# A change to a kernel

A Trainium2 kernel in raw Bass. Each change is traced through the code before it is run; then its result is given, and at the end why.

## The inputs

From the reference program:

~~~python
D_MODEL = 1024
BATCH = 1
SEQ = 1024
DEPTH = 1
ATTN_HEADS = 8
ATTN_HEAD_DIM = 64
ATTN_V_DIM = 2 * ATTN_HEAD_DIM
ATTN_WIDTH = ATTN_HEADS * 2 * ATTN_HEAD_DIM
Q_BLOCK = 128
CONV_WIDTH = 512
CONV_K = 3
POOL_WINDOWS = (2, 4, 8, 16)
POOL_GROUP = 128
POOL_WIDTH = POOL_GROUP * len(POOL_WINDOWS)
N_BRANCH = 3
D_FF = -(-8 * D_MODEL // (3 * 256)) * 256
EPS = 1e-6
OFF_Q = 0
OFF_K = OFF_Q + ATTN_WIDTH
OFF_V = OFF_K + ATTN_WIDTH
OFF_CB = OFF_V + ATTN_WIDTH
OFF_CC = OFF_CB + CONV_WIDTH
OFF_CH = OFF_CC + CONV_WIDTH
OFF_POOL = OFF_CH + CONV_WIDTH
OFF_GATE = OFF_POOL + POOL_WIDTH
IN_COLS = OFF_GATE + N_BRANCH * D_MODEL
kernel_name = "hybrid_diffattn_conv_pool_gated"
_drawn_inputs = setup_inputs
def setup_inputs(seed: int = 0) -> dict:
    key = jax.random.key(seed)
    ks = jax.random.split(key, 24)
    f32 = jnp.float32
    nrm = lambda k, shape, fan_in: jax.random.normal(k, shape, f32) * fan_in ** -0.5
    gain = lambda k, shape: 1.0 + 0.02 * jax.random.normal(k, shape, f32)
    L, D = DEPTH, D_MODEL
    return {
        "x": jax.random.normal(ks[0], (BATCH, SEQ, D), f32),
        "g_pre_mix": gain(ks[1], (L, D)),
        "w_in": nrm(ks[2], (L, D, IN_COLS), D),
        "b_gate": 0.02 * jax.random.normal(ks[3], (L, N_BRANCH * D), f32),
        "lambda_q1": 0.1 * jax.random.normal(ks[4], (L, ATTN_HEAD_DIM), f32),
        "lambda_k1": 0.1 * jax.random.normal(ks[5], (L, ATTN_HEAD_DIM), f32),
        "lambda_q2": 0.1 * jax.random.normal(ks[6], (L, ATTN_HEAD_DIM), f32),
        "lambda_k2": 0.1 * jax.random.normal(ks[7], (L, ATTN_HEAD_DIM), f32),
        "subln_g": gain(ks[8], (L, ATTN_V_DIM)),
        "w_attn_proj": nrm(ks[9], (L, ATTN_WIDTH, D), ATTN_WIDTH),
        "conv_w": nrm(ks[10], (L, CONV_K, CONV_WIDTH), CONV_K),
        "w_conv_proj": nrm(ks[11], (L, CONV_WIDTH, D), CONV_WIDTH),
        "pool_w": nrm(ks[12], (L, len(POOL_WINDOWS), POOL_GROUP, POOL_GROUP), POOL_GROUP),
        "pool_scale": 1.0 + 0.1 * jax.random.normal(ks[13], (L, POOL_WIDTH), f32),
        "w_pool_proj": nrm(ks[14], (L, POOL_WIDTH, D), POOL_WIDTH),
        "w_out": nrm(ks[15], (L, D, D), D),
        "g_post_mix": gain(ks[16], (L, D)),
        "g_pre_ffn": gain(ks[17], (L, D)),
        "w_gate_up": nrm(ks[18], (L, D, 2 * D_FF), D),
        "w_down": nrm(ks[19], (L, D_FF, D), D_FF),
        "g_post_ffn": gain(ks[20], (L, D)),
    }
def setup_inputs(seed=0):
    import zlib
    import numpy as np
    out = dict(_drawn_inputs(seed))
    spreads = {}
    factors = {'b_gate': 8.0,
     'lambda_k1': 4.161,
     'lambda_q2': 4.429,
     'subln_g': 6.254,
     'g_post_mix': 3.472,
     'g_pre_ffn': 3.462,
     'g_post_ffn': 18.538,
     'pool_scale': 2.692}
    for name, (base, spread) in spreads.items():
        noise = np.random.default_rng([zlib.crc32(name.encode()), seed]).standard_normal(out[name].shape)
        drawn = base * np.exp(spread * noise) if base else spread * noise
        out[name] = __import__('jax').numpy.asarray(drawn.astype(out[name].dtype))
    for name, factor in factors.items():
        out[name] = (out[name] * factor).astype(out[name].dtype)
    return out
~~~

## The kernel

This version passes the check below. Parts that the changes do not touch are left out, as marked.

~~~python
import math
from contextlib import ExitStack, contextmanager
import concourse.bass as bass
from concourse import mybir
F32 = mybir.dt.float32
F32R = mybir.dt.float32r
ALU = mybir.AluOpType
ACT = mybir.ActivationFunctionType
AX_X = mybir.AxisListType.X
P = 128
HALF = 512
EPS = 1e-6
MASKED = -1e30
WINDOWS = (2, 4, 8, 16)
HH, LL = 0, 1
PASSES = ((HH, HH), (HH, LL), (LL, HH))
class Count:
    def __init__(self):
        self.first, self.step, self.turn = 0, 0, 0
    def at(self, plus=0):
        v = self.first + plus
        return self.turn * self.step + v if self.step else v
    def slot(self, ring, plus=0):
        assert self.step % ring == 0
        return (self.first + plus) % ring
    def rounds(self, ring, plus=0):
        v = (self.first + plus) // ring
        return self.turn * (self.step // ring) + v if self.step else v
    def next(self, by=1):
        self.first += by
@contextmanager
def turns(eng, n, advance):
    before = {c: c.first for c in advance}
    with eng.Fori(0, n) as turn:
        for c, step in advance.items():
            c.step, c.turn = step, turn
        yield turn
        for c, step in advance.items():
            assert c.first - before[c] == step, (c.first - before[c], step)
            c.first, c.step, c.turn = before[c] + n * step, 0, 0
def wait_for(eng, sem, value):
    if not isinstance(value, int) or value > 0:
        eng.wait_ge(sem, value)
def wait_apart(eng, passed, sem, value):
    wait_for(eng, sem, value)
    if not isinstance(value, int):
        eng.sem_inc(passed, 1)
def build(nc, x, g_pre_mix, w_in, b_gate, lambda_q1, lambda_k1, lambda_q2, lambda_k2, subln_g,
          w_attn_proj, conv_w, w_conv_proj, pool_w, pool_scale, w_pool_proj, w_out, g_post_mix,
          g_pre_ffn, w_gate_up, w_down, g_post_ffn, out):
    _, S, D = x.shape
    HD = lambda_q1.shape[1]
    HV = 2 * HD
    HEADS = w_attn_proj.shape[1] // HV
    CW = conv_w.shape[2]
    CT = CW // P
    KT = D // P
    TT = S // P
    FF = w_down.shape[1]
    FT = FF // P
    FC = FT // 2
    LAMBDA_INIT = 0.8 - 0.6 * math.exp(-0.3 * 0)
    assert S == D == 2 * HALF and KT == TT == HEADS == 8 and HV == P and CT == len(WINDOWS) == 4 and FC == 11
    OFF_Q, OFF_K, OFF_V = 0, D, 2 * D
# ... lines 65 to 71 stand in the diff
            return ctx.enter_context(nc.semaphore(name))
        BASE = 16512
        R1 = BASE
        R2 = R1 + 65536
        R2B = R2 + 32768
        RF = R2 + 65536
        RRAW = RF + 32768
        RRING = RRAW + 8192
        RT = RRING + 16384
        RM = RT + 4096
        RC = RM + 4 * 4096 + 32
        consts_at = [RC]
        def at(name, shape, dt, offset):
            return nc.alloc_sbuf_tensor_at(name, shape, dt, offset=offset)
        def const(name, shape, dt=F32):
            size = math.prod(shape[1:]) * 4
            t = at(name, shape, dt, consts_at[0])
            consts_at[0] += (size + 31) // 32 * 32
# ... lines 90 to 97 stand in the diff
        vh = at("vh", [P, 2, 2, TT, HV], F32R, R2 + 32768)
        pt = at("pt", [P, 2, 2, TT, P], F32R, R2 + 49152)
        ya = at("ya", [P, 2, HEADS, S], F32R, R2)
# ... lines 101 to 109 left out
        hn = at("hn", [P, 2, KT, S], F32R, R2)
# ... lines 111 to 117 left out
        v_raw = at("v_raw", [P, TT, HV], F32, RF + 24576)
        y_row = at("y_row", [P, 2, HV], F32, RF + 28672)
        junk_o = at("junk_o", [P, HV], F32, RF + 28672 + 1024)
# ... lines 121 to 127 stand in the diff
        ring = at("ring", [P, 2, 2, 1024], F32R, RRING)
        y_out = at("y_out", [P, 2, 2, S], F32R, RM)
        gate = at("gate", [P, 2, S], F32, RM)
# ... lines 131 to 136 left out
        g_pre_ffn_b = at("g_pre_ffn_b", [P, D], F32, RM + 4096)
        x1 = at("x1", [P, 2, D], F32, RM + 8192)
        row = at("row", [P, D], F32, RT)
# ... lines 140 to 147 stand in the diff
        conv_k = const("conv_k", [P, 3, CT])
        scale_p = const("scale_p", [P, CT])
        over_t = const("over_t", [P, 16])
# ... lines 151 to 166 left out
        ps = ctx.enter_context(nc.psum_tensor("ps", [P, 8, 512], F32))
        TB = (4, 5)
        U_BANK, PROJ_BANK = 6, 7
        def proj_bank(first, part):
            return (U_BANK, PROJ_BANK)[part % 2] if first else PROJ_BANK
# ... lines 172 to 177 stand in the diff
        groups_done = sem("groups_done")
        evacuated = [sem(f"evacuated{i}") for i in range(4)]
        tr_done = [sem(f"tr_done{i}") for i in range(2)]
        tr_free = [sem(f"tr_free{i}") for i in range(2)]
        tr_hi = sem("tr_hi")
# ... lines 183 to 189 left out
        sp_passed, act_passed, pool_passed = sem("sp_passed"), sem("act_passed"), sem("pool_passed")
        pool_step, dve_step = sem("pool_step"), sem("dve_step")
# ... lines 192 to 202 left out
        d_ready, d_hi, d_lo = sem("d_ready"), sem("d_hi"), sem("d_lo")
        yp_hi, yc_hi, yc_lo = sem("yp_hi"), sem("yc_hi"), sem("yc_lo")
        merged_ready = sem("merged_ready")
# ... lines 206 to 217 stand in the diff
            return raw_first[:, m, :] if m < 4 else raw[:, m - 4, :] if m < 6 else raw_last[:, m - 6, :]
        def wait_evacuated(eng, g, plus=0):
            eng.wait_ge(evacuated[g.slot(4, plus)], g.rounds(4, plus + 4))
        block = ctx.enter_context(nc.Block())
        @block.sync
        def _(sp):
            n = Count()
            def load(src, cols=P):
                slot = n.slot(2)
                wait_apart(sp, sp_passed, w_lo, n.at(-1))
                dst = raw[:, slot, :]
                if cols:
                    dst = dst.rearrange("p (k c) -> p k c", c=cols)[:, 0:src.shape[1], :]
                sp.dma_start(dst, src).then_inc(raw_landed[slot], 16)
                n.next()
            def tile_of(w, first, cols=P):
                return w[0].rearrange("(k p) c -> p k c", p=P)[:, :, bass.ds(first, cols)]
# ... lines 235 to 271 left out
            load(tile_of(w_pool_proj, 0, 2 * P), 2 * P)
            for m2 in range(KT // 2):
                if m2 < KT // 2 - 1:
# ... lines 275 to 295 stand in the diff
            sp.wait_ge(out_stored, 16 * TT)
        @block.gpsimd
        def _(pool):
            x_h = x[0]
            step, g = Count(), Count()
            def did(ins):
                ins.then_inc(pool_step, 1)
                step.next()
                pool.wait_ge(pool_step, step.at())
# ... lines 305 to 410 left out
            def residual(b, i, last=False):
                wait_apart(pool, pool_passed, squared, tile.at(TT + 1))
                rstd_of(b, 1)
                pool.wait_ge(x1_ready, tile.at(1))
                pool.dma_start(x1_dram[bass.ds(i * P, P), :], x1[:, b, :]).then_inc(x1_stored[b], 16)
                wait_apart(pool, pool_passed, x1_squared, tile.at(1))
                rstd_of(b, 2)
                if not last:
                    pool.wait_ge(x1_stored[b], tile.rounds(2, 2) * 16)
                    pool.wait_ge(hn_rows, tile.at(1))
                    pool.dma_start(x1[:, b, :], x_h[bass.ds((i + 2) * P, P), :]).then_inc(x_landed[b], 16)
                tile.next()
            with turns(pool, (TT - 2) // 2, {tile: 2, step: 4}) as it:
                residual(0, it * 2)
# ... lines 425 to 439 stand in the diff
                wait_for(pool, out_ready, i - 1)
                rstd_of(i % 2, 3)
        @block.scalar
        def _(act):
# ... lines 444 to 446 left out
            def copy(dst, src, **kw):
                return act.activation(dst, src, ACT.Copy, **kw)
            def split(dst, elems=1024, cols=0, free=None):
                slot = n.slot(2)
                act.wait_ge(raw_landed[slot], n.rounds(2, 2 - KT) * 16)
                if free:
                    wait_for(act, *free)
                src = raw[:, slot, 0:elems]
                copy(dst, src.rearrange("p (k c) -> p k c", c=cols) if cols else src).then_inc(w_hi, 1)
                n.next()
# ... lines 457 to 459 left out
            def split_next():
                split_ring((groups_done, g.at()))
# ... lines 462 to 690 left out
            def residual(b, i, first=False, last=False):
# ... lines 692 to 694 left out
                bank = g.slot(4)
# ... lines 696 to 716 left out
            hn_hi(TT - 1)
            def silu_half(half):
                act.wait_ge(groups_done, g.at(1))
# ... lines 720 to 759 stand in the diff
                    g.next()
                wait_for(act, rstd_ready, 3 * TT + i - 1)
                act.wait_ge(squared, 2 * TT + i)
# ... lines 763 to 765 left out
        def _(dve):
# ... lines 767 to 769 left out
            def did(ins):
                ins.then_inc(dve_step, 1)
                step.next()
                dve.wait_ge(dve_step, step.at())
            def lo(dst, src, hi):
                return dve.tensor_tensor(dst, src, hi.bitcast(F32), ALU.subtract)
            def split(buf, elems=1024, cols=0):
                slot = n.slot(2)
                dve.wait_ge(w_hi, n.at(1))
                src = raw[:, slot, 0:elems]
                lo(buf(LL), src.rearrange("p (k c) -> p k c", c=cols) if cols else src, buf(HH)).then_inc(w_lo, 1)
                n.next()
            def split_next():
                slot = r.slot(2)
                split(lambda s: ring[:, slot, s, :])
                r.next()
# ... lines 786 to 832 left out
            def proj_lo_of(par, which, half, first=False):
                dve.wait_ge(proj_hi, p.at(1))
                buf, s = (kt, qt)[which], slice(HALF * half, HALF * (half + 1))
# ... lines 836 to 852 left out
            def masked(i):
                dve.wait_ge(scores_done, t.at(1))
                block = ps[:, i // 4:i // 4 + 3:2, P * (i % 4):P * (i % 4 + 1)]
# ... lines 856 to 999 left out
            with turns(dve, KT // 4, {n: 6, r: 6, g: 16}) as it:
                for j in range(2):
# ... lines 1002 to 1005 left out
                    for i in range(2):
                        for half in range(2):
                            dve.wait_ge(groups_done, g.at(1))
                            bank = g.slot(4)
# ... lines 1010 to 1048 left out
            def residual(b, i, first=False, last=False):
# ... lines 1050 to 1054 left out
                for half in range(2):
                    s = slice(HALF * half, HALF * (half + 1))
                    dve.scalar_tensor_tensor(row[:, s], ps[:, g.slot(4), :], rstd[:, b, 1:2], g_post_mix_b[:, s],
                                             ALU.mult, ALU.mult).then_inc(evacuated[g.slot(4)], 1)
# ... lines 1059 to 1061 left out
                dve.wait_ge(x_landed[b], tile.rounds(2, TT) * 16)
                dve.tensor_tensor(x1[:, b, :], x1[:, b, :], row[:, :], ALU.add).then_inc(x1_ready, 1)
# ... lines 1064 to 1069 left out
                dve.scalar_tensor_tensor(row[:, :], x1[:, b, :], rstd[:, b, 2:3], g_pre_ffn_b[:, :],
                                         ALU.mult, ALU.mult).then_inc(hn_rows, 1)
# ... lines 1072 to 1075 left out
            with turns(dve, (TT - 2) // 2, {r: 2, g: 4, tile: 2, trs: 4}) as it:
                residual(1, it * 2 + 1)
                residual(0, it * 2 + 2)
# ... lines 1079 to 1138 stand in the diff
                    dve.wait_ge(groups_done, g.at(1))
                    f = ff_sum[:, i, HALF * half:HALF * (half + 1)]
                    dve.tensor_tensor(f, f, ps[:, g.slot(4), :], ALU.add).then_inc(evacuated[g.slot(4)], 1)
                    g.next()
                if i == 0:
                    dve.wait_ge(g3_landed, 16)
                    dve.wait_ge(x1_landed, 16 * TT)
# ... lines 1146 to 1149 left out
        def _(pe):
            n, r, g, p = Count(), Count(), Count(), Count()
            tr = [Count(), Count()]
            def job_weights():
                pe.wait_ge(w_lo, n.at(1))
                n.next()
            def group(operands, weights=None, midway=None):
                bank = g.slot(4)
# ... lines 1158 to 1174 left out
            def job(moving, cols=P, blocks=KT, order=None):
                job_weights()
                slot = r.slot(2)
                w = ring[:, slot].rearrange("p s (k c) -> p s k c", c=cols)
                for m, half in order or [(m, half) for m in range(cols // P) for half in range(2)]:
                    group((w[:, a, k, P * m:P * (m + 1)], moving[:, b, k, HALF * half:HALF * (half + 1)])
                          for k in range(blocks) for a, b in PASSES)
                r.next()
# ... lines 1183 to 1256 left out
            def step_of(par, i, lag=0, first=False, last=False):
# ... lines 1258 to 1264 left out
                if lag < 2 and not (first and i < 1):
                    before = (i - 1) % TT
                    diff_transposed(before)
                    newer = (1, before // 4)
# ... lines 1269 to 1347 left out
            pe.wait_ge(w_lo, n.at())
# ... lines 1349 to 1362 left out
            gate_or_up(1, 0, midway=hn_transposed)
            for b in range(2):
                pe.wait_ge(tr_free[b], tr[b].at())
# ... lines 1366 to 1406 stand in the diff
                last.then_inc(groups_done, 1)
                g.next()
            down((1, 0), 0, first=2)
# ... lines 1410 to 1413 left out
def kernel(**inputs):
# ... lines 1415 to 1424 left out
    shape = arrays["in_x_dram"].shape
# ... lines 1426 to 1429 left out
~~~

## The check

Each version is built for the chip and then run in the instruction-level simulator with its race detector on. The run must end, and the outputs must be finite and agree with the reference within bounds. A version can fail by a data race, a semaphore race, a deadlock, NaN or inf, wrong values, a read of memory that it has not written, or a refusal by the build. The simulator fills memory that was never written with NaN and refuses most reads of bytes that still belong to an earlier tile.

## Change 1, to the kernel above

~~~diff
--- before.py
+++ after.py
@@ -65,7 +65,7 @@
     OFF_CB = 3 * D
     OFF_CC, OFF_CH, OFF_POOL = OFF_CB + CW, OFF_CB + 2 * CW, OFF_CB + 3 * CW
     OFF_GATE = OFF_POOL + len(WINDOWS) * P
-    GROUPS = 2 * TT + 4 * (KT - 1) + 4 * 4 + 6 * CT + 4 * KT + 4 * KT + 2 * TT + 8 * FC + 2 * TT * (FC - 1)
+    GROUPS = 2 * TT + 4 * (KT - 1) + 4 * 4 + 6 * CT + 4 * KT + 4 * KT + 2 * TT + 8 + 2 * TT * (FC - 1)
     ctx = ExitStack()
     with ctx:
         def sem(name):
@@ -90,8 +90,11 @@
             return t
         xn = at("xn", [P, 2, KT, S], F32R, R1)
         w_o = at("w_o", [P, 2, KT, D], F32R, R1)
-        ff_sum = at("ff_sum", [P, TT, D], F32, R1)
-        hf = at("hf", [P, 2, 2, 2, S], F32R, R1 + 32768)
+        S_AT = {3: R1, 2: R1 + 16384, 1: R1 + 32768, 4: R1 + 49152}
+        s_op = {j: at(f"s_op{j}", [P, 2, 4, HALF], F32R, S_AT[j]) for j in S_AT}
+        s_raw = {j: at(f"s_raw{j}", [P, 2, 4, HALF], F32, S_AT[j]) for j in S_AT}
+        w_d = at("w_d", [P, 2, 2, 2, D], F32R, R1)
+        ff_sum = at("ff_sum", [P, TT, D], F32, R1 + 32768)
         w_v = at("w_v", [P, 2, KT, D], F32R, R2)
         qt = at("qt", [P, 2, 2, S], F32R, R2)
         kt = at("kt", [P, 2, 2, S], F32R, R2 + 16384)
@@ -121,7 +124,16 @@
         u_lo = at("u_lo", [P, HV], F32, RF + 28672 + 1536)
         u_row = at("u_row", [P, 2, HV], F32, RF + 28672 + 2048)
         merged = at("merged", [P, KT, S], F32, RF)
-        w_d = at("w_d", [P, 2, 2, 2, D], F32R, RF)
+        T_SLOTS = ("T3", "B11", "B21", "T2", "T4", "B22", "T1")
+        t_op = {name: at(f"t_op_{name}", [P, 2, 4, P], F32R, RF + 4096 * j if j < 6 else RT)
+                for j, name in enumerate(T_SLOTS)}
+        pair = [at(f"pair{b}", [P, KT, 2 * P], F32, (RF + 24576, RRAW)[b]) for b in range(2)]
+        raw_down = at("raw_down", [P, 2, 1024], F32, RF + 24576)
+        b1_copy = at("b1_copy", [P, HALF], F32, RRING)
+        a1_copy = at("a1_copy", [P, HALF], F32, RRING + 2048)
+        a2_copy = at("a2_copy", [P, HALF], F32, RRING + 4096)
+        up_sum = at("up_sum", [P, HALF], F32, RRING + 6144)
+        hf_out = at("hf_out", [P, 2, S], F32, RRING + 8192)
         raw_first = at("raw_first", [P, KT // 2, 1024], F32, RM)
         raw_last = at("raw_last", [P, KT // 4, 1024], F32, RRING)
         raw = at("raw", [P, 2, 1024], F32, RRAW)
@@ -140,8 +152,11 @@
         silu = at("silu", [P, S], F32, RM)
         hf_raw = at("hf_raw", [P, S], F32, RM + 4096)
         g_post_ffn_b = at("g_post_ffn_b", [P, D], F32, RM)
-        x1_again = at("x1_again", [P, TT, D], F32, R2)
-        out_t = at("out_t", [P, TT, D], F32, R2B)
+        gated_ff = at("gated_ff", [P, 2, S], F32, RM)
+        t_raw = {name: at(f"t_raw_{name}", [P, 4, P], F32, RM + 8192 + 2048 * j)
+                 for j, name in enumerate(("T1", "T2", "T3", "T4"))}
+        x1_again = at("x1_again", [P, 2, KT, S], F32, R2)
+        out_t = at("out_t", [P, TT, D], F32, RF)
         ident = const("ident", [P, P])
         mask = const("mask", [P, 2, P])
         bias_g = const("bias_g", [P, 3 * KT])
@@ -172,6 +187,7 @@
         v_dram = nc.dram_tensor("v_scratch", (S, D), F32).ap()
         y_dram = nc.dram_tensor("y_scratch", (HEADS, P, 2 * S), F32).ap()
         x1_dram = nc.dram_tensor("x1_scratch", (S, D), F32).ap()
+        hf_dram = nc.dram_tensor("hf_scratch", (FF, S), F32).ap()
         raw_landed = [sem(f"raw_landed{i}") for i in range(2)]
         first_landed = [sem(f"first_landed{i}") for i in range(KT)]
         w_hi, w_lo = sem("w_hi"), sem("w_lo")
@@ -206,12 +222,39 @@
         m_hi, m_lo = sem("m_hi"), sem("m_lo")
         x1_ready, x1_squared, hn_rows = sem("x1_ready"), sem("x1_squared"), sem("hn_rows")
         x1_stored = [sem(f"x1_stored{i}") for i in range(2)]
-        hf_hi, hf_lo = sem("hf_hi"), sem("hf_lo")
-        sum_zero = sem("sum_zero")
+        s_added, s_summed, s_hi, s_lo = sem("s_added"), sem("s_summed"), sem("s_hi"), sem("s_lo")
+        pair_landed = [sem(f"pair_landed{b}") for b in range(2)]
+        t_summed, t_hi, t_lo = sem("t_summed"), sem("t_hi"), sem("t_lo")
+        products_done, copied, combined = sem("products_done"), sem("copied"), sem("combined")
+        last_gate_read = sem("last_gate_read")
+        silu_ready, hidden_ready = sem("silu_ready"), sem("hidden_ready")
+        first_ready, first_stored = sem("first_ready"), sem("first_stored")
+        hf_stored = [sem(f"hf_stored{i}") for i in range(4)]
         out_ready = sem("out_ready")
         out_stored = sem("out_stored")
         x1_landed = sem("x1_landed")
         C_ORDER = [((0, 0), (0, 1), (1, 0), (1, 1))] * (KT // 2 - 1) + [((0, 0), (1, 0), (0, 1), (1, 1))]
+        QUADS = 2 * (FC - 1)
+        BANKS = ((4, 5, 6), (7, 0, 1))
+        T_AT = {"T3": 1, "B11": 2, "B21": 3, "T2": 4, "T4": 5, "T1": 6, "B22": 7}
+        G_FFN = 2 * TT + 4 * (KT - 1) + 4 * 4 + 6 * CT + 4 * KT + 4 * KT + 2 * TT
+        def after(first, name):
+            if first:
+                return {"P7": 1, "P1": 2, "P2": 3, "P6": 4, "P4": 5, "P5": 6}[name]
+            return {"P7": 1, "P1": 2, "P3 before": 3, "P2": 4, "P6": 5, "P4": 6, "P5": 7}[name]
+        def corner(tile, name):
+            k, c = int(name[1]) - 1, int(name[2]) - 1
+            return tile[:, 4 * k:4 * k + 4, P * c:P * (c + 1)]
+        def hidden_part(c, half):
+            return hf_out[:, c, HALF * half:HALF * (half + 1)]
+        def gated_part(c, half):
+            return gated_ff[:, c, HALF * half:HALF * (half + 1)]
+        def hf_tile(par, s, f):
+            return hn[:, s, 4 * par + 2 * f:4 * par + 2 * f + 2, HALF:S]
+        def hf_tokens(par, s, f, i):
+            return hn[:, s, 4 * par + 2 * f + i // 4, HALF + P * (i % 4):HALF + P * (i % 4 + 1)]
+        def x1_tile(i):
+            return x1_again[:, i // 4, 2 * (i % 4):2 * (i % 4) + 2, 0:HALF]
         def v_part(m):
             return slice(2 * (m % 4), 2 * (m % 4) + 2), slice(HALF * (m // 4), HALF * (m // 4) + HALF)
         def first_tile(m):
@@ -275,21 +318,45 @@
                     load(tile_of(w_pool_proj, 2 * P * (m2 + 1), 2 * P), 2 * P)
                 for i in range(2):
                     load(tile_of(w_out, P * (2 * m2 + i)))
-            def ffn_chunk(c, last=False):
-                load(tile_of(w_gate_up, c * (2 * P) + FF))
-                load(tile_of(w_gate_up, c * (2 * P) + P))
-                load(tile_of(w_gate_up, c * (2 * P) + (P + FF)))
-                if not last:
-                    load(tile_of(w_gate_up, (c + 1) * (2 * P)))
+            load(tile_of(w_gate_up, 0))
+            load(tile_of(w_gate_up, FF))
+            quad = Count()
+            def load_pair(b, first, col):
+                if not first:
+                    wait_apart(sp, sp_passed, t_lo, quad.at(-1) * 7)
+                sp.dma_start(pair[b][:, :, :], tile_of(w_gate_up, col, 2 * P)).then_inc(pair_landed[b], 16)
+                quad.next()
+            sp.wait_ge(m_lo, TT)
+            load_pair(0, True, 2 * P)
+            load(tile_of(w_gate_up, P))
+            load(tile_of(w_gate_up, P + FF))
+            sp.wait_ge(w_lo, n.at())
+            load_pair(1, True, 2 * P + FF)
+            with turns(sp, FC - 2, {quad: 2}) as it:
+                load_pair(0, False, it * (2 * P) + 4 * P)
+                load_pair(1, False, it * (2 * P) + (4 * P + FF))
+            def load_down(src):
+                slot = n.slot(2)
+                wait_apart(sp, sp_passed, w_lo, n.at(-1))
+                sp.dma_start(raw_down[:, slot, :], src).then_inc(raw_landed[slot], 16)
+                n.next()
+            stored = Count()
+            def down_chunk(c):
                 for f in range(2):
-                    load(w_down[0, bass.ds(c * (2 * P) + P * f, P), :], 0)
-            load(tile_of(w_gate_up, 0))
-            ffn_chunk(0)
-            with turns(sp, (FC - 3) // 2, {n: 12}) as it:
-                ffn_chunk(it * 2 + 1)
-                ffn_chunk(it * 2 + 2)
-            ffn_chunk(FC - 2)
-            ffn_chunk(FC - 1, last=True)
+                    load_down(w_down[0, bass.ds(c * (2 * P) + P * f, P), :])
+                for b in range(4):
+                    wait_apart(sp, sp_passed, hf_stored[b], stored.at(1) * 16)
+                stored.next()
+                for f in range(2):
+                    load_down(hf_dram[bass.ds(c * (2 * P) + P * f, P), :])
+            sp.wait_ge(t_lo, 7 * (QUADS - 1))
+            for f in range(2):
+                load_down(w_down[0, P * f:P * (f + 1), :])
+            sp.wait_ge(first_stored, 32)
+            for f in range(2):
+                load_down(hf_dram[P * f:P * (f + 1), :])
+            with turns(sp, FC - 1, {n: 4, stored: 1}) as it:
+                down_chunk(it + 1)
             for i in range(TT):
                 sp.wait_ge(out_ready, i + 1)
                 sp.dma_start(out[0, P * i:P * (i + 1), :], out_t[:, i, :]).then_inc(out_stored, 16)
@@ -425,15 +492,36 @@
                 residual(1, it * 2 + 1)
             residual(0, TT - 2, last=True)
             residual(1, TT - 1, last=True)
-            pool.wait_ge(tr_free[0], TT + HEADS * TT + TT)
-            for i in range(TT):
-                pool.memset(ff_sum[:, i, :], 0.0).then_inc(sum_zero, 1)
+            pool.wait_ge(groups_done, G_FFN)
+            pool.wait_ge(tr_free[0], TT + HEADS * TT + 4)
+            pool.wait_ge(tr_free[1], TT + HEADS * (TT + TT // 2) + 4)
+            def whole(dst, kh, half):
+                s = slice(HALF * half, HALF * (half + 1))
+                pool.tensor_tensor(dst, hn[:, HH, 4 * kh:4 * kh + 4, s].bitcast(F32),
+                                   hn[:, LL, 4 * kh:4 * kh + 4, s].bitcast(F32), ALU.add).then_inc(s_added, 1)
+            whole(s_raw[2][:, HH], 0, 0)
+            whole(s_raw[4][:, HH], 1, 0)
+            pool.wait_ge(tr_free[1], TT + HEADS * (TT + TT // 2) + TT)
+            whole(s_raw[1][:, HH], 1, 1)
+            pool.wait_ge(s_summed, 3)
+            pool.wait_ge(s_added, 2)
+            pool.tensor_tensor(s_raw[4][:, LL], s_raw[4][:, HH], s_raw[2][:, LL], ALU.subtract).then_inc(s_added, 1)
             for b in range(2):
                 pool.wait_ge(x1_stored[b], 16 * TT // 2)
+            for f in range(2):
+                pool.wait_ge(first_ready, 2 * f + 2)
+                pool.dma_start(hf_dram[P * f:P * (f + 1), :], hf_raw[:, :]).then_inc(first_stored, 16)
+            hidden = Count()
+            with turns(pool, FC - 1, {hidden: 4}) as it:
+                for c, half in ((0, 0), (0, 1), (1, 1), (1, 0)):
+                    wait_apart(pool, pool_passed, hidden_ready, hidden.at(1))
+                    pool.dma_start(hf_dram[bass.ds(it * (2 * P) + (2 * P + P * c), P), HALF * half:HALF * (half + 1)],
+                                   hidden_part(c, half)).then_inc(hf_stored[2 * c + half], 16)
+                    hidden.next()
             pool.wait_ge(groups_done, GROUPS - 2 * TT)
             for i in range(TT):
-                pool.dma_start(x1_again[:, i, :], x1_dram[P * i:P * (i + 1), :]).then_inc(x1_landed, 16)
-            pool.wait_ge(hf_lo, 2 * FT)
+                pool.dma_start(x1_tile(i), x1_dram[P * i:P * (i + 1), :].rearrange("p (a c) -> p a c", a=2))\
+                    .then_inc(x1_landed, 16)
             pool.dma_start(g_post_ffn_b[:, :], g_post_ffn[0, :].partition_broadcast(P)).then_inc(g3_landed, 16)
             for i in range(TT):
                 pool.wait_ge(squared, 2 * TT + i + 1)
@@ -720,40 +808,122 @@
                 act.activation(silu[:, HALF * half:HALF * (half + 1)], ps[:, g.slot(4), :], ACT.Silu)\
                     .then_inc(evacuated[g.slot(4)], 1)
                 g.next()
-            def take_hf(par, f, half):
-                wait_evacuated(act, g)
-                s = slice(HALF * half, HALF * (half + 1))
-                copy(hf[:, par, HH, f, s], hf_raw[:, s]).then_inc(hf_hi, 1)
-                g.next()
-            def ffn_chunk(par, first=False, last=False):
+            pr, quad, chunk = Count(), Count(), Count()
+            sums_n = Count()
+            def t_hi_of(name, b, summed=False):
+                if summed:
+                    act.wait_ge(t_summed, sums_n.at(1))
+                    sums_n.next()
+                    src = t_raw[name][:, :, :]
+                else:
+                    src = corner(pair[b], name)
+                copy(t_op[name][:, HH], src).then_inc(t_hi, 1)
+            def bank_copy(dst, bank):
+                copy(dst[:, :], ps[:, bank, :]).then_inc(copied, 1)
+            def silu_of(c, half, src=None):
+                part = gated_part(c, half)
+                return act.activation(part, part if src is None else src, ACT.Silu)
+            def ff_quad(kind, first=False, last=False):
+                alpha, beta, gamma = BANKS[kind]
+                act.wait_ge(products_done, pr.at(after(first, "P7")))
+                wait_for(act, combined, quad.at() * 3)
+                bank_copy(b1_copy, beta)
+                t_hi_of("T1", kind, True)
+                if kind == 1:
+                    silu_of(1, 1).then_inc(silu_ready, 1)
+                act.wait_ge(products_done, pr.at(after(first, "P1")))
+                bank_copy(a1_copy, alpha)
+                if not first:
+                    act.wait_ge(products_done, pr.at(after(first, "P3 before")))
+                t_hi_of("B22", kind)
+                if kind == 1:
+                    wait_for(act, hidden_ready, chunk.at() * 4)
+                    silu_of(1, 0, ps[:, BANKS[0][0], :]).then_inc(last_gate_read, 1)
+                if not last:
+                    t_hi_of("T3", 1 - kind, True)
+                    act.wait_ge(pair_landed[1 - kind], quad.rounds(2, 3) * 16)
+                    t_hi_of("B11", 1 - kind)
+                act.wait_ge(products_done, pr.at(after(first, "P6")))
+                bank_copy(a2_copy, alpha)
+                if not last:
+                    t_hi_of("B21", 1 - kind)
+                else:
+                    for f in range(2):
+                        split_down(w_d[:, 0, HH, f, :])
+                if kind == 0:
+                    act.wait_ge(combined, quad.at() * 3 + 1)
+                    silu_of(0, 0).then_inc(silu_ready, 1)
+                if not last:
+                    t_hi_of("T2", 1 - kind, True)
+                act.wait_ge(products_done, pr.at(after(first, "P4")))
+                if not last:
+                    t_hi_of("T4", 1 - kind, True)
+                else:
+                    for f in range(2):
+                        split_down(hf_tile(0, HH, f))
+                if kind == 0:
+                    act.wait_ge(combined, quad.at() * 3 + 2)
+                    silu_of(0, 1).then_inc(silu_ready, 1)
+                else:
+                    chunk.next()
+                pr.next(6 if first else 7)
+                quad.next()
+            def split_down(dst, free=None):
+                slot = n.slot(2)
+                act.wait_ge(raw_landed[slot], n.rounds(2, 2 - KT) * 16)
+                if free:
+                    wait_for(act, *free)
+                src = raw_down[:, slot, :]
+                copy(dst, src if len(dst.shape) == 2 else src.rearrange("p (a c) -> p a c", a=2)).then_inc(w_hi, 1)
+                n.next()
+            def s_hi_of(kept):
+                copy(s_op[kept][:, HH], s_raw[kept][:, LL]).then_inc(s_hi, 1)
+            for half in range(2):
+                wait_evacuated(act, g, half - 2)
+            silu_half(0)
+            g.next()
+            act.wait_ge(s_summed, 1)
+            s_hi_of(3)
+            silu_half(1)
+            split_next()
+            g.next()
+            act.wait_ge(s_summed, 2)
+            s_hi_of(1)
+            split_next()
+            act.wait_ge(s_summed, 3)
+            s_hi_of(2)
+            act.wait_ge(pair_landed[0], 16)
+            t_hi_of("T3", 0, True)
+            t_hi_of("B11", 0)
+            act.wait_ge(s_added, 4)
+            s_hi_of(4)
+            for half in range(2):
+                wait_evacuated(act, g, half - 2)
+            for half in range(2):
+                silu_half(half)
+            t_hi_of("B21", 0)
+            t_hi_of("T2", 0, True)
+            t_hi_of("T4", 0, True)
+            g.next(2)
+            ff_quad(0, first=True)
+            ff_quad(1)
+            with turns(act, FC - 3, {pr: 14, quad: 2, chunk: 1, sums_n: 8}):
+                for kind in range(2):
+                    ff_quad(kind)
+            ff_quad(0)
+            ff_quad(1, last=True)
+            def prepare(par, free):
                 for f in range(2):
-                    if not first or f == 1:
-                        split_next()
-                    for half in range(2):
-                        wait_evacuated(act, g, half - 2)
-                    if first and f == 0:
-                        for half in range(2):
-                            silu_half(half)
-                            if half == 1:
-                                split_next()
-                            take_hf(par, f, half)
-                        continue
-                    for half in range(2):
-                        silu_half(half)
-                    if f == 0 or not last:
-                        split_next()
-                    for half in range(2):
-                        if f == 1:
-                            split(w_d[:, par, HH, half, :], free=(groups_done, g.at()))
-                        take_hf(par, f, half)
-            ffn_chunk(0, first=True)
-            with turns(act, (FC - 3) // 2, {n: 12, r: 8, g: 48}):
-                for par in (1, 0):
-                    ffn_chunk(par)
-                    g.next(16)
-            ffn_chunk(1)
-            g.next(16)
-            ffn_chunk(0, last=True)
+                    split_down(w_d[:, par, HH, f, :], free)
+                for f in range(2):
+                    split_down(hf_tile(par, HH, f), free)
+            prepare(1, (products_done, 7 * QUADS))
+            g.next(2 * TT)
+            with turns(act, (FC - 3) // 2, {n: 8, g: 4 * TT}):
+                for par in (0, 1):
+                    prepare(par, (groups_done, g.at()))
+                    g.next(2 * TT)
+            prepare(0, (groups_done, g.at()))
             for i in range(TT):
                 for half in range(2):
                     wait_evacuated(act, g)
@@ -1079,60 +1249,175 @@
             split_next()
             residual(1, TT - 1, last=True)
             hn_lo(TT - 1)
-            u = Count()
             def hidden(half, newer):
                 wait_evacuated(dve, g, -newer)
                 dve.wait_ge(groups_done, g.at(1))
-                wait_for(dve, hf_hi, u.at(half - 1))
                 s = slice(HALF * half, HALF * (half + 1))
                 dve.tensor_tensor(hf_raw[:, s], silu[:, s], ps[:, g.slot(4), :], ALU.mult)\
                     .then_inc(evacuated[g.slot(4)], 1)
                 g.next()
-            def ffn_chunk(par, first=False, last=False):
-                for f in range(2):
-                    if not first or f == 1:
-                        split_next()
-                    if first and f == 0:
-                        for half in range(2):
-                            g.next()
-                            if half == 1:
-                                split_next()
-                            hidden(half, 1)
-                    else:
-                        g.next(2)
-                        if f == 0 or not last:
-                            split_next()
-                        for half in range(2):
-                            if f == 1:
-                                split(lambda s: w_d[:, par, s, half, :])
-                            hidden(half, 2)
-                    for half in range(2):
-                        dve.wait_ge(hf_hi, u.at(half + 1))
-                        s = slice(HALF * half, HALF * (half + 1))
-                        lo(hf[:, par, LL, f, s], hf_raw[:, s], hf[:, par, HH, f, s]).then_inc(hf_lo, 1)
-                    u.next(2)
-            def add_down():
+            pr, quad, chunk = Count(), Count(), Count()
+            sums_n, t_n = Count(), Count()
+            def t_sum(name, b):
+                if name in ("T2", "T4"):
+                    dve.wait_ge(t_summed, sums_n.at())
+                in0, in1, op = {"T3": (corner(pair[b], "B22"), corner(pair[b], "B12"), ALU.subtract),
+                                "T2": (t_raw["T3"][:, :, :], corner(pair[b], "B11"), ALU.add),
+                                "T4": (corner(pair[b], "B21"), t_raw["T2"][:, :, :], ALU.subtract),
+                                "T1": (corner(pair[b], "B12"), corner(pair[b], "B11"), ALU.subtract)}[name]
+                dve.tensor_tensor(t_raw[name][:, :, :], in0, in1, op).then_inc(t_summed, 1)
+                sums_n.next()
+            def t_lo_of(name, b):
+                dve.wait_ge(t_hi, t_n.at(1))
+                src = t_raw[name][:, :, :] if name in t_raw else corner(pair[b], name)
+                lo(t_op[name][:, LL], src, t_op[name][:, HH]).then_inc(t_lo, 1)
+                t_n.next()
+            def combine(kind, c, half, bank, kept, n_copy, n_combined):
+                dve.wait_ge(copied, quad.at() * 3 + n_copy)
+                if kind == 0:
+                    dve.tensor_tensor(gated_part(c, half), ps[:, bank, :], kept[:, :], ALU.add).then_inc(combined, 1)
+                    return
+                wait_for(dve, hidden_ready, chunk.at() * 4 + (n_combined - 1))
+                dve.tensor_tensor(up_sum[:, :], ps[:, bank, :], kept[:, :], ALU.add).then_inc(combined, 1)
+                dve.wait_ge(combined, quad.at() * 3 + n_combined)
+                wait_for(dve, hf_stored[2 * c + half], chunk.at() * 16)
+                dve.wait_ge(silu_ready, chunk.at() * 3 + n_combined)
+                dve.tensor_tensor(hidden_part(c, half), up_sum[:, :], gated_part(c, half), ALU.mult)\
+                    .then_inc(hidden_ready, 1)
+            def last_up(product):
+                dve.wait_ge(products_done, product)
+                dve.wait_ge(last_gate_read, chunk.at())
+                wait_for(dve, hf_stored[2], chunk.at(-1) * 16)
+                dve.tensor_tensor(hidden_part(1, 0), ps[:, BANKS[1][0], :], gated_part(1, 0), ALU.mult)\
+                    .then_inc(hidden_ready, 1)
+            def ff_quad(kind, first=False, last=False):
+                alpha, beta, gamma = BANKS[kind]
+                t_lo_of("T1", kind)
+                if not last:
+                    dve.wait_ge(pair_landed[1 - kind], quad.rounds(2, 3) * 16)
+                    t_sum("T3", 1 - kind)
+                t_lo_of("B22", kind)
+                if not last:
+                    t_lo_of("T3", 1 - kind)
+                if kind == 0 and not first:
+                    last_up(pr.at(after(first, "P3 before")))
+                if first:
+                    dve.wait_ge(first_stored, 32)
+                dve.wait_ge(products_done, pr.at(after(first, "P2")))
+                combine(kind, 0, 0, gamma, a1_copy, 2, 1)
+                if not last:
+                    t_sum("T2", 1 - kind)
+                    t_lo_of("B11", 1 - kind)
+                    t_lo_of("B21", 1 - kind)
+                    t_sum("T4", 1 - kind)
+                    t_lo_of("T2", 1 - kind)
+                else:
+                    split_down(lambda s: w_d[:, 0, s, 0, :])
+                    split_down(lambda s: w_d[:, 0, s, 1, :])
+                dve.wait_ge(products_done, pr.at(after(first, "P4")))
+                combine(kind, 0, 1, beta, a2_copy, 3, 2)
+                if not last:
+                    t_sum("T1", 1 - kind)
+                    t_lo_of("T4", 1 - kind)
+                else:
+                    split_down(lambda s: hf_tile(0, s, 0))
+                dve.wait_ge(products_done, pr.at(after(first, "P5")))
+                combine(kind, 1, 1, alpha, b1_copy, 1, 3)
+                if last:
+                    split_down(lambda s: hf_tile(0, s, 1))
+                if kind == 1:
+                    chunk.next()
+                pr.next(6 if first else 7)
+                quad.next()
+            def split_down(buf):
+                slot = n.slot(2)
+                dve.wait_ge(w_hi, n.at(1))
+                src, dst = raw_down[:, slot, :], buf(LL)
+                lo(dst, src if len(dst.shape) == 2 else src.rearrange("p (a c) -> p a c", a=2), buf(HH))\
+                    .then_inc(w_lo, 1)
+                n.next()
+            def s_lo_of(kept, n_hi):
+                dve.wait_ge(s_hi, n_hi)
+                lo(s_op[kept][:, LL], s_raw[kept][:, LL], s_op[kept][:, HH]).then_inc(s_lo, 1)
+            g.next()
+            dve.wait_ge(groups_done, G_FFN)
+            dve.wait_ge(tr_free[0], TT + HEADS * TT + TT)
+            did(dve.tensor_tensor(s_raw[1][:, LL], hn[:, HH, 0:4, HALF:S].bitcast(F32),
+                                  hn[:, LL, 0:4, HALF:S].bitcast(F32), ALU.add))
+            dve.wait_ge(s_added, 1)
+            dve.tensor_tensor(s_raw[3][:, LL], s_raw[2][:, HH], s_raw[1][:, LL], ALU.subtract).then_inc(s_summed, 1)
+            dve.wait_ge(s_summed, 1)
+            dve.wait_ge(s_added, 3)
+            dve.tensor_tensor(s_raw[1][:, LL], s_raw[1][:, LL], s_raw[1][:, HH], ALU.add).then_inc(s_summed, 1)
+            hidden(0, 1)
+            split_next()
+            dve.wait_ge(s_summed, 2)
+            dve.tensor_tensor(s_raw[2][:, LL], s_raw[1][:, LL], s_raw[2][:, HH], ALU.subtract).then_inc(s_summed, 1)
+            s_lo_of(3, 1)
+            g.next()
+            hidden(1, 1)
+            wait_evacuated(dve, g, -1)
+            dve.sem_inc(first_ready, 2)
+            split_next()
+            dve.wait_ge(pair_landed[0], 16)
+            for b in range(2):
+                dve.wait_ge(x1_stored[b], 16 * TT // 2)
+            t_sum("T3", 0)
+            t_sum("T2", 0)
+            t_sum("T4", 0)
+            t_sum("T1", 0)
+            s_lo_of(1, 2)
+            dve.wait_ge(s_added, 4)
+            s_lo_of(2, 3)
+            t_lo_of("T3", 0)
+            t_lo_of("B11", 0)
+            s_lo_of(4, 4)
+            g.next(2)
+            dve.wait_ge(first_stored, 16)
+            hidden(0, 2)
+            t_lo_of("B21", 0)
+            t_lo_of("T2", 0)
+            t_lo_of("T4", 0)
+            hidden(1, 2)
+            for half in range(2):
+                wait_evacuated(dve, g, half - 2)
+            dve.sem_inc(first_ready, 2)
+            ff_quad(0, first=True)
+            ff_quad(1)
+            with turns(dve, FC - 3, {pr: 14, quad: 2, chunk: 1, sums_n: 8, t_n: 14}):
+                for kind in range(2):
+                    ff_quad(kind)
+            ff_quad(0)
+            ff_quad(1, last=True)
+            last_up(7 * QUADS)
+            def prepared(par, part):
+                split_down((lambda s: w_d[:, par, s, part, :]) if part < 2 else (lambda s: hf_tile(par, s, part - 2)))
+            def add_down(par, first=False):
                 for i in range(TT):
                     for half in range(2):
                         dve.wait_ge(groups_done, g.at(1))
                         f = ff_sum[:, i, HALF * half:HALF * (half + 1)]
-                        dve.tensor_tensor(f, f, ps[:, g.slot(4), :], ALU.add).then_inc(evacuated[g.slot(4)], 1)
+                        if first:
+                            done = dve.tensor_copy(f, ps[:, g.slot(4), :])
+                        else:
+                            done = dve.tensor_tensor(f, f, ps[:, g.slot(4), :], ALU.add)
+                        done.then_inc(evacuated[g.slot(4)], 1)
                         g.next()
-            ffn_chunk(0, first=True)
-            dve.wait_ge(sum_zero, TT)
-            with turns(dve, (FC - 3) // 2, {n: 12, r: 8, g: 48, u: 8}):
+                    if i % 2 == 0:
+                        prepared(1 - par, i // 2)
+            add_down(0, first=True)
+            with turns(dve, (FC - 3) // 2, {n: 8, g: 4 * TT}):
                 for par in (1, 0):
-                    ffn_chunk(par)
-                    add_down()
-            ffn_chunk(1)
-            add_down()
-            ffn_chunk(0, last=True)
+                    add_down(par)
+            for part in range(4):
+                prepared(0, part)
             def finish(i):
                 b = i % 2
                 dve.wait_ge(rstd_ready, 3 * TT + i + 1)
                 did(dve.scalar_tensor_tensor(ff_sum[:, i, :], ff_sum[:, i, :], rstd[:, b, 3:4], g_post_ffn_b[:, :],
                                              ALU.mult, ALU.mult))
-                dve.tensor_tensor(out_t[:, i, :], x1_again[:, i, :], ff_sum[:, i, :], ALU.add)\
+                dve.tensor_tensor(out_t[:, i, :].rearrange("p (a c) -> p a c", a=2), x1_tile(i),
+                                  ff_sum[:, i, :].rearrange("p (a c) -> p a c", a=2), ALU.add)\
                     .then_inc(out_ready, 1)
             for i in range(TT):
                 for half in range(2):
@@ -1366,41 +1651,86 @@
             gate_or_up(0, 1)
             gate_or_up(1, 1)
             r.next(2)
-            u = Count()
-            def ffn_chunk(first=False):
+            for _ in range(2):
+                job(hn)
+            pr, quad, chunk = Count(), Count(), Count()
+            def a_block(half, kh):
+                return lambda s, k: hn[:, s, 4 * kh + k, HALF * half:HALF * (half + 1)]
+            def s_block(j):
+                return lambda s, k: s_op[j][:, s, k, :]
+            def product(bank, name, block, opens=False):
+                for k in range(4):
+                    for a, b in PASSES:
+                        last = pe.matmul(ps[:, bank, :], t_op[name][:, a, k, :], block(b, k),
+                                         start=opens and (k, a, b) == (0, HH, HH),
+                                         stop=(k, a, b) == (3, LL, HH), skip_group_check=True)
+                last.then_inc(products_done, 1)
+            def third(alpha):
+                pe.wait_ge(t_lo, quad.at() * 7)
+                pe.wait_ge(combined, quad.at() * 3)
+                product(alpha, "B22", s_block(4))
+            def ff_quad(kind, first=False):
+                alpha, beta, gamma = BANKS[kind]
+                pe.wait_ge(t_lo, quad.at() * 7 + T_AT["T3"])
+                product(beta, "T3", s_block(3), opens=True)
+                pe.wait_ge(t_lo, quad.at() * 7 + T_AT["B11"])
+                if kind == 0:
+                    wait_for(pe, last_gate_read, chunk.at())
+                else:
+                    wait_for(pe, hidden_ready, chunk.at() * 4)
+                product(alpha, "B11", a_block(0, 0), opens=True)
                 if not first:
-                    job(hn)
-                    n.next(2)
-                    job(hn)
-                for _ in range(2):
-                    job(hn)
-                u.next(4)
+                    if first is None:
+                        pe.wait_ge(s_lo, 4)
+                    third(BANKS[1 - kind][0])
+                pe.wait_ge(t_lo, quad.at() * 7 + T_AT["B21"])
+                product(gamma, "B21", a_block(0, 1), opens=True)
+                pe.wait_ge(t_lo, quad.at() * 7 + T_AT["T2"])
+                if first:
+                    pe.wait_ge(s_lo, 3)
+                pe.wait_ge(copied, quad.at() * 3 + 2)
+                product(alpha, "T2", s_block(2))
+                pe.wait_ge(t_lo, quad.at() * 7 + T_AT["T4"])
+                product(beta, "T4", a_block(1, 1))
+                pe.wait_ge(t_lo, quad.at() * 7 + T_AT["T1"])
+                pe.wait_ge(copied, quad.at() * 3 + 3)
+                product(alpha, "T1", s_block(1))
+                quad.next()
+                if kind == 1:
+                    chunk.next()
+            pe.wait_ge(s_lo, 1)
+            ff_quad(0, first=True)
+            for j in range(4):
+                wait_evacuated(pe, g, j - 4)
+            ff_quad(1, first=None)
+            with turns(pe, FC - 2, {quad: 2, chunk: 1}):
+                for kind in range(2):
+                    ff_quad(kind)
+            third(BANKS[1][0])
             def down_part(par, i, half, k, bank, start=False, stop=False):
                 f, (a, b) = k // 3, PASSES[k % 3]
-                return pe.matmul(ps[:, bank, :], hf[:, par, a, f, P * i:P * (i + 1)],
+                return pe.matmul(ps[:, bank, :], hf_tokens(par, a, f, i),
                                  w_d[:, par, b, f, HALF * half:HALF * (half + 1)], start=start, stop=stop)
             def down(pars, newer, first=0):
                 pe.wait_ge(w_lo, n.at(-newer))
-                pe.wait_ge(hf_lo, u.at(-4 if newer else 0))
                 for i in range(first, TT):
                     for half in range(2):
-                        group((hf[:, par, a, f, P * i:P * (i + 1)], w_d[:, par, b, f, HALF * half:HALF * (half + 1)])
+                        group((hf_tokens(par, a, f, i), w_d[:, par, b, f, HALF * half:HALF * (half + 1)])
                               for par in pars for f in range(2) for a, b in PASSES)
-            ffn_chunk(first=True)
-            with turns(pe, (FC - 3) // 2, {n: 12, r: 8, g: 48, u: 8}):
+            n.next(4)
+            down((0,), 0)
+            with turns(pe, (FC - 3) // 2, {n: 8, g: 4 * TT}):
                 for par in (1, 0):
-                    ffn_chunk()
-                    down((1 - par,), 3)
-            ffn_chunk()
-            down((0,), 3)
-            ffn_chunk()
-            n.next(2)
+                    n.next(4)
+                    down((par,), 0)
+            n.next(4)
+            pe.wait_ge(w_lo, n.at())
             for j in range(4):
                 wait_evacuated(pe, g, j - 4)
                 for k in range(6):
                     down_part(1, j // 2, j % 2, k, g.slot(4, j), start=k == 0)
+            n.next(4)
             pe.wait_ge(w_lo, n.at())
-            pe.wait_ge(hf_lo, u.at())
             for j in range(4):
                 for k in range(6):
                     last = down_part(0, j // 2, j % 2, k, g.slot(4), stop=k == 5)
~~~

### Trace

1. The hunks in order.
 - `GROUPS` falls to 8 FFN groups plus `2 * TT * (FC - 1)` down groups.
 - R1 now holds `s_op`/`s_raw` (4 × 16 KiB), `w_d` (R1..+32K) and `ff_sum` (+32K..+64K).
 - RF/RT hold `t_op`, RF+24576/RRAW hold `pair`, `raw_down` aliases `pair[0]`, RRING holds copies and `hf_out`.
 - RM holds `gated_ff` and `t_raw`. `x1_again` goes into token half 0 of `hn`, and `out_t` to RF.
 - `hf_dram` and about twenty semaphores are new.
 - SP loads pairs, then down rows. Pool forms sums and stores hidden rows. ACT and DVE split, copy and combine. PE runs seven products per quad in `BANKS`.

2. Is the algebra right? With A indexed by token half and K half, `s_raw[2]` HH = A11, `s_raw[1]` LL = A21, `s_raw[1]` HH = A22, `s_raw[4]` HH = A12. The code gives S3 = A11−A21, S1 = A21+A22, S2 = S1−A11, S4 = A12−S2. It gives T3 = B22−B12, T2 = T3+B11, T4 = B21−T2, T1 = B12−B11. Gamma + a1 = P2+P1 is C11. Beta + a2 = P7−P4+U2 is C21 (T4's sign is reversed). Alpha + b1 = U2+P5+P7 is C22. Alpha after `third` = U2+P5+P3 is C12. The destinations (0,0), (0,1), (1,1), (1,0) as (column, half) match.

3. Do in-place S operands overwrite live data? `s_hi_of(2)` destroys A11, read last by the third `s_summed` operation; ACT waits `s_summed, 3`. `s_hi_of(1)` destroys A22 after `s_summed, 2`. `s_hi_of(4)` waits `s_added, 4`, the only reader of A12. `s_lo_of(2, 3)` destroys S2's raw form after DVE's `s_added, 4`. PE needs S3, S2, S4 at `s_lo` 1, 3, 4, matching the order 3, 1, 2, 4.

4. Product numbering. The first quad has 6 products, 19 quads have 7, and a final `third` has 1: 6+133+1 = 140 = `7 * QUADS`. PE order T3, B11, (third), B21, T2, T4, T1 matches `after`. The t_hi and t_lo orders are both T3, B11, B21, T2, T4, T1, B22, matching `T_AT`. DVE sums 4 per quad and ACT consumes 4; at quad 0, ACT's T1 wait is `t_summed` 4, which DVE has already produced.

5. Can a t_op be rewritten under PE? T3 and B11 are rewritten after P1 and P3-before; B11's own use is P1. B21 and T2 follow P6, T4 follows P4, T1 follows the next P7, and B22 follows the next P3-before. Each use is finished. `t_raw` is rewritten by DVE only after its own `t_lo_of` of that name, which waited on ACT's t_hi.

6. Pair loads. For quad 2 the wait is `quad.at(-1) * 7` = 7, all of set 0. A middle trip, quad 10, waits 63, which ends set 8. Quad 19 waits 126, ending set 17. `quad.rounds(2, 3)` gives 1, 2, 2 in quads 0, 1, 2, the right landing count. `raw_down` replaces `pair[0]` at t_lo 133, which ends set 18, its last user.

7. PSUM banks: kind 0 uses 4, 5, 6 and kind 1 uses 7, 0, 1. T2 into alpha waits a1's copy; b1 was copied earlier, so T4 into beta is safe. T1 waits `copied` +3. `third` waits `combined, quad.at() * 3`, so alpha has been read. Reopening alpha waits `last_gate_read` or `hidden_ready`; beta and gamma are covered by the preceding `third`, with the first kind-1 quad behind PE's evacuation waits. Separate banks avoid the collision that the Trainium skill's PSUM page describes, and `opens` is set only on the first matmul of each bank. Before the down groups reuse 0 and 1, the last `third` waits combined 60.

8. Silu and hidden parts. `silu_ready` runs (0,0), (0,1), (1,1), matching `n_combined`. `gated_part(1, 0)` is rewritten after `hidden_ready` chunk·4. `hf_out` reuse waits `hf_stored` at chunk·16; `last_up` after `chunk.next()` uses `at(-1)`, the same count. The next store on a semaphore therefore follows the earlier full 16, as the DMA page of the Trainium skill requires. Pool's order (0,0), (0,1), (1,1), (1,0) matches DVE.

9. The first hidden rows. After `hidden(1, 1)`, `wait_evacuated(dve, g, -1)` covers only the second half. Could half 0 still be unwritten at `first_ready`? Both are issued on DVE in order, and the PSUM page of the Trainium skill calls that queue strict FIFO; the VectorE page adds that the next operation starts after the drain. The second operation's completion therefore covers the first. The second row waits both halves, `first_stored` 16 protects `hf_raw`, and 32 precedes `gated_ff`.

10. Is there a cycle? DVE's T4 of set q+1 needs ACT after P4 of q; P4 needs copies and older operands only. `third` in q needs combines of q−1, which need P5 of q−1. ACT's `hidden_ready` wait in kind 1 needs `last_up` in DVE's preceding kind-0 quad. Pool's start needs `s_summed` 3, which DVE produces before waiting on `first_stored`. No edge returns.

11. Down phase. SP loads 44 rows; ACT splits 4+4+32+4 = 44 and DVE the same. PE runs chunk 0, eight in the loop, then 9 with 10: 16·10 = 160 groups, matching `GROUPS`. `w_d` parity 0 replaces `s_op3` after P6; parity 1 replaces `s_op2` after 140 products. `hf_tile(0, ...)` takes A21's bytes, never a direct product operand; `hf_tile(1, ...)` takes A22's after 140. Chunk 2 waits the group count at the end of chunk 0. The first `add_down` copies, so `ff_sum` needs no zeroing.

12. Other aliases. `pair[0]` waits `m_lo, TT`, `pair[1]` waits all w_lo, and `t_raw` over `x1` waits both `x1_stored`. `out_t` in RF follows all products and splits. `x1_again` sits in token half 0, last read by products. Constants start above RM+16384, where `t_raw` ends. Pool touches SBUF only. The transposes' `tr_free` increments and some late scratch buffers are left out; the printed totals are consistent with one bank per K half.

13. The riskiest new access is the rewriting of alpha and its operands across overlapping quads. It closes by `pe.wait_ge(combined, quad.at() * 3)` with `last_gate_read` and `hidden_ready`. No printed line yields a fault, so a pass is forecast, with residual doubt over omitted buffers and transpose counts.

Verdict before the run: it passes the check (chance of passing: 82 in 100).

### Result

The version passed the check. It also gave the right result on a Trainium2 chip.

## Why change 1 passed

A near version failed with a data race:

~~~text
RaceCondition: Single-core race (core 0)
READ(hn_76) without proper synchronization with prior op WRITE(hn_76) which is DVE instruction #1039, but this READ is only synchronized with DVE instructions through #1038.
Prior Instruction I-5251 : DVE TensorTensor wait:S[tr_hi]>=191 out=[dt.float32r@hn_76_set+9088:[[16384, 128], [1024, 4], [1, 128]]] in=[dt.float32@ps_set+2048:[[4096, 128], [1, 512]], dt.float32@hn_76_set+896:[[16384, 128], [1024, 4], [1, 128]]] op=AluOpType.subtract  update:S[tr_free0]++1
[cut]
~~~

From that version to this one:

~~~diff
--- before.py
+++ after.py
@@ -1278,4 +1278,5 @@
                     dve.tensor_tensor(gated_part(c, half), ps[:, bank, :], kept[:, :], ALU.add).then_inc(combined, 1)
                     return
+                wait_for(dve, hidden_ready, chunk.at() * 4 + (n_combined - 1))
                 dve.tensor_tensor(up_sum[:, :], ps[:, bank, :], kept[:, :], ALU.add).then_inc(combined, 1)
                 dve.wait_ge(combined, quad.at() * 3 + n_combined)
@@ -1341,4 +1342,5 @@
             g.next()
             dve.wait_ge(groups_done, G_FFN)
+            dve.wait_ge(tr_free[0], TT + HEADS * TT + TT)
             did(dve.tensor_tensor(s_raw[1][:, LL], hn[:, HH, 0:4, HALF:S].bitcast(F32),
                                   hn[:, LL, 0:4, HALF:S].bitcast(F32), ALU.add))
@@ -1366,4 +1368,5 @@
             t_sum("T1", 0)
             s_lo_of(1, 2)
+            dve.wait_ge(s_added, 4)
             s_lo_of(2, 3)
             t_lo_of("T3", 0)
~~~

The riskiest place is the first operation DVE runs for the sums. `s_raw[1][:, LL]` is formed from `hn[:, HH, 0:4, HALF:S]` and `hn[:, LL, 0:4, HALF:S]`. DVE has just written the low part of the last token tile there, in `hn_lo(TT - 1)`. This version first runs `dve.wait_ge(tr_free[0], TT + HEADS * TT + TT)`, which is 8 + 64 + 8 = 80.

The near version lacked that line. The message names a DVE subtract as the writer, with `out` at `hn_76_set+9088` and `update:S[tr_free0]++1`. Each `hn` half is 8 × 1024 = 8192 elements per partition, so 9088 is LL, K block 0, tokens 896 to 1023. The pattern covers K blocks 0 to 3, all inside the slice that the sum reads. The read was ordered only through DVE #1038, one short of #1039. The reader's name is cut off. Of the three waits that the repair adds, only this one stands before a read of `hn`, and it waits on the semaphore that the named write increments, so the reader is this sum.

The deciding rule is that queue order on DVE does not by itself make a same-engine read-after-write safe. The message shows the checker enforcing it, and the VectorE page states it for the chip (the drain is not a data-visibility fence). Whether the near version goes wrong on a chip is not run.

The trace in hindsight. No step settled the near version's hazard. Step 12 came closest but left it aside: "The transposes' `tr_free` increments and some late scratch buffers are left out". DVE's own wait for 80 and the `hn` sum behind it are printed, yet no step asks whether DVE's last `hn` write is ordered before that read. The pass settles that doubt for the simulator, and the chip run gave the right result.

Step 9's "the next operation starts after the drain" is incomplete: the VectorE page adds that an operation that is not held starts earlier, and that the drain is not a visibility fence. The conclusion there rests on in-order completion.

The recounts hold: 140 products, waits 7, 63, 126 and 133, 44 rows, 160 groups.

To carry over. When new Vector work reads SBUF that the same engine wrote shortly before, look for a wait on the semaphore which that last write increments, and check that its value counts that write.
